# A change to a kernel

A Trainium2 kernel in raw Bass. Each change is traced through the code before it is run; then its result is given, and at the end why.

## The inputs

From the reference program:

~~~python
D_MODEL = 1024
BATCH = 1
SEQ = 512
DEPTH = 1
N_META = 16
EPS = 1e-6
D_FF = 2816
MLA_HEADS = 8
MLA_Q_RANK = 256
MLA_KV_RANK = 128
MLA_NOPE = 64
MLA_ROPE = 32
MLA_V = 64
ROPE_THETA = 10000.0
Q_BLOCK = 128
GDN_HEADS = 8
GDN_DK = 64
GDN_DV = 64
CONV_K = 4
CHUNK = 64
SPLITS = (MLA_Q_RANK, MLA_KV_RANK, MLA_ROPE,
          GDN_HEADS * GDN_DK, GDN_HEADS * GDN_DK, GDN_HEADS * GDN_DV,
          GDN_HEADS, GDN_HEADS, GDN_HEADS * GDN_DV,
          D_MODEL, D_MODEL)
D_IN = sum(SPLITS)
GDN_CONV_CH = 2 * GDN_HEADS * GDN_DK + GDN_HEADS * GDN_DV
HEAD_DIM = 64
D_MIX = D_MODEL
A_HEADS = D_MIX // 2 // HEAD_DIM
A_KV = A_HEADS // 4
B_HEADS = D_MIX // 2 // HEAD_DIM
B_KV = B_HEADS // 4
D_A = A_HEADS * HEAD_DIM
D_B = B_HEADS * HEAD_DIM
KV_A = A_KV * HEAD_DIM
KV_B = B_KV * HEAD_DIM
N_HEADS_TOTAL = A_HEADS + B_HEADS
SWA_WINDOW = 128
ATTN_BLOCK = 128
CMP_LEN = 32
CMP_STRIDE = 16
CMP_HIDDEN = 256
SEL_LEN = 64
SEL_TOPK = 16
NSA_WINDOW = 512
NSA_Q_CHUNK = 32
def setup_inputs(seed=0):
    out = dict(first_inputs(seed))
    for name, value in second_inputs(seed + 1).items():
        if name != "x":
            out[name + "_2"] = value
    return out
def setup_inputs(seed=0):
    import zlib
    import numpy as np
    out = dict(_drawn_inputs(seed))
    spreads = {}
    factors = {'ffn1_norm': 5.821,
     'mix_norm': 4.563,
     'q_norm': 8.0,
     'kv_norm': 8.0,
     'gdn_norm': 7.908,
     'ffn2_norm': 7.483,
     'final_norm': 2.902,
     'b_ada_2': 8.0,
     'norm_gain_2': 5.818,
     'b_nsa_gate_2': 8.0,
     'q_gain_a_2': 8.0,
     'k_gain_a_2': 8.0,
     'sinks_2': 49.783,
     'q_gain_b_2': 8.0,
     'k_gain_cmp_2': 8.0,
     'k_gain_sel_2': 8.0,
     'k_gain_win_2': 8.0,
     'cmp_pos_k_2': 8.0,
     'cmp_pos_v_2': 3.282,
     'w_cmp_k1_2': 5.766,
     'w_cmp_k2_2': 5.322,
     'rel_bias_2': 4.322}
    for name, (base, spread) in spreads.items():
        noise = np.random.default_rng([zlib.crc32(name.encode()), seed]).standard_normal(out[name].shape)
        drawn = base * np.exp(spread * noise) if base else spread * noise
        out[name] = __import__('jax').numpy.asarray(drawn.astype(out[name].dtype))
    for name, factor in factors.items():
        out[name] = (out[name] * factor).astype(out[name].dtype)
    return out
~~~

## The kernel

This version passes the check below. Parts that the changes do not touch are left out, as marked.

~~~python
import math
from contextlib import ExitStack
import numpy as np
import concourse.bass as bass
from concourse import mybir
P = 128
D_MODEL, SEQ, N_META, D_FF = 1024, 512, 16, 2816
EPS = 1e-6
KD = D_MODEL // P
T1 = N_META + SEQ
HT = T1 // 2
NH = 8
FJ = D_FF // P
FH = FJ // 2
QT = SEQ // P
CH = 64
# ... lines 17 to 51 left out
for _name, _c in [("ident", 128), ("ones", 128), ("bones", 128), ("cos", T1), ("sin", T1),
                  ("mA", 256), ("mB", 256), ("cneg", 4 * NCMP), ("c01", 4 * NCMP), ("i64", CH),
                  ("mlater", CH), ("hs", 4 * NH), ("hm", 64), ("lvl", LEVELS * CH), ("sel", 4 * 128),
# ... lines 55 to 59 left out
def build(nc, io):
# ... lines 61 to 66 left out
    def at(name, shape, dtype, off):
        return nc.alloc_sbuf_tensor_at(name, shape, dtype, offset=off)
# ... lines 69 to 73 left out
    def place(name, shape, dtype=f32):
# ... lines 75 to 77 left out
        return at(name, shape, dtype, off)
# ... lines 79 to 86 left out
    MOD = place("MOD", [P, 24])
    CST = place("CST", [P, 8])
# ... lines 89 to 91 left out
    NSINK = place("NSINK", [P, NH])
# ... lines 93 to 96 left out
    def region(start, *items):
        off, out = start, []
        for name, shape, dtype in items:
            out.append(at(name, shape, dtype, off))
# ... lines 101 to 107 left out
    RSTD, SQ, _ = region(a_u, ("RSTD", [P, T1], f32), ("SQ", [P, KD, T1], f32))
    _, _, GH, GL, TANH, SILU, GF, ADA, SILUC, JUNK, SILUT, _ = region(
# ... lines 110 to 113 left out
    GHS, GLS, _ = region(a_u + size([P, T1]) + size([P, 48]), ("GHS", [P, FH, SEQ], f32r), ("GLS", [P, FH, SEQ], f32r))
# ... lines 115 to 119 left out
    RQ, RK, _ = region(a_u + 8 * size([P, T1]) + size([P, 3, T1]), ("RQ", [P, T1], f32), ("RK", [P, T1], f32))
# ... lines 121 to 129 left out
    CHM, _ = region(a_qk, ("CHM", [P, 2, P], f32r))
# ... lines 131 to 134 left out
    GSQ, _ = region(a_tr - size([P, 8, T1]), ("GSQ", [P, 8, T1], f32))
    TR, a_prc = region(a_tr, ("TR", [40, 4, NROW], f32))
    EU, _ = region(a_tr, ("EU", U3, f32))
    PRC, GPB, _ = region(a_prc, ("PRC", [P, 12, NROW], f32), ("GPB", [P, NU], f32))
# ... lines 139 to 145 left out
    VTANH, _ = region(arena + 2 * size(U3), ("VTANH", [P, 4, T1], f32))
# ... lines 147 to 150 left out
    VN, _ = region(a_qk + 3 * size(U3), ("VN", [P, 2, 4, CH], f32))
    UL2, UH2, _ = region(a_prc + 12 * size([P, NROW]) - 2 * size([P, KD, SEQ]), ("UL2", [P, KD, SEQ], f32r),
                         ("UH2", [P, KD, SEQ], f32r))
    GOH, GOL, OSQ, OR, ZT, _ = region(
# ... lines 155 to 159 left out
    P2, VT, DT, OC, a_oc = region(
        a_v, ("P2", [P, 21, SEQ], f32), ("VT", [P, QT, TOKEN_COLS], f32),
        ("DT", [P, 16, 256], f32), ("OC", [P, QT, SEQ], f32))
    W1K, _ = region(a_v + 13 * size([P, SEQ]), ("W1K", [P, 16, 256], f32))
    W1V, _ = region(a_oc - size([P, QT, SEQ]) - size([P, 16, 256]), ("W1V", [P, 16, 256], f32))
    XP, _ = region(a_oc - size([P, QT, SEQ]), ("XP", [P, 2, 16, 64], f32))
    HTN, HCT, _ = region(a_oc, ("HTN", [P, 256], f32), ("HCT", [P, 256], f32))
    CPT, _ = region(a_oc, ("CPT", [NCMP, 2, NH, P], f32))
# ... lines 168 to 171 left out
    KSQ, KRS, _ = region(a_psq, ("KSQ", [P, 32], f32), ("KRS", [P, 32], f32))
    PSQ, PRS = (TAB[:, TABS[x]:TABS[x] + 2 * SEQ].rearrange("p (a b) -> p a b", a=2) for x in ("cos", "lvl"))
    CPB, _ = region(a_v, ("CPB", [P, 4 * NH, NCMP], f32))
    YH, YL, _ = region(arena, ("YH", [P, KD, SEQ], f32r), ("YL", [P, KD, SEQ], f32r))
    PB2, PTS2, NM2, RS2, RI2, NMF, YW, _ = region(
        a_oc, ("PB2", [P, 2, 2, SEQ], f32), ("PTS2", [P, 2, 2, SEQ], f32), ("NM2", [P, 12 * NH], f32),
        ("RS2", [P, 12 * NH], f32), ("RI2", [P, 12 * NH], f32), ("NMF", [P, 2, 16], f32),
        ("YW", [P, SEQ], f32))
    OB, YF, _ = region(a_v, ("OB", [P, SEQ], f32), ("YF", [P, SEQ], f32))
    DSB = KEEP[:, 0:SEQ]
    RIX = PSQ[:, 0, :]
    PS = ctx.enter_context(nc.psum_tensor("PS", [P, 8, 512], f32))
# ... lines 184 to 217 left out
    def load_h(eng, i):
        ks = slice(i * KD // 2, (i + 1) * KD // 2)
# ... lines 220 to 242 left out
    s_ps, max_rdy, exp_rdy = sem("scores_in_psum"), sem("max_ready"), sem("exp_ready")
# ... lines 244 to 284 left out
    U0, I0, G0 = 4 * NH, 4 * QT, QT
# ... lines 286 to 296 left out
    def stream(eng, name, body, straight=False, first=0):
        n0, count = START[name], COUNT[name]
        at_ = ORDER.index(name)
        after = chunk_width(ORDER[at_ + 1], 0) if at_ + 1 < len(ORDER) else 0
        head = 2 if n0 == 0 else first
# ... lines 302 to 309 left out
        if trips > 1:
# ... lines 311 to 315 left out
            done = head + 2 * trips
        else:
            done = head
        for j in range(done, count):
# ... lines 320 to 331 left out
    def runs(b):
        out, r = [], 0
        while r < UB:
            t, n = divmod(b * UB + r, NCH)
            m = min(UB - r, NCH - n)
            out.append((t, n, m, r))
            r += m
        return out
    R8, A8, B8 = slice(32, 32 + NH), slice(64, 64 + NH), slice(96, 96 + NH)
# ... lines 341 to 343 left out
    def pieces(w):
        return [(0, w, 0)] if w <= 512 else [(0, HT, 512 - HT), (HT, HT, 0)]
    def head_pairs():
        out = []
        for qi in range(QT):
            for b, kind in enumerate(("A", "sel", "win")):
                for j in range(4):
                    first = max(qi - 1, 0) if kind == "A" else 0
                    w = P * (qi + 1 - first)
                    out.append(dict(qi=qi, b=b, kind=kind, j=j, first=first, w=w, near=min(w, 2 * P),
# ... lines 354 to 359 stand in the diff
    def scored(i, p):
        return 2 * i + p + 1 if i < WIDE else WIDE + i + 1
    def scores(i, p, a, b):
        x = LATENT[i]
        if x["n"] > SEQ:
            return PS[:, 2 * p:2 * p + 2, :].rearrange("p a b -> p (a b)")[:, a:b]
        return PS[:, 2 * (i % 2) + p, a:b]
    block = ctx.enter_context(nc.Block())
    @block.sync
    def _(sp):
# ... lines 370 to 389 left out
        def spread_rows():
# ... lines 391 to 394 left out
            for i, (t, landed) in enumerate(((EU, kx_ld), (QX, qx_ld))):
# ... lines 396 to 399 left out
                                 bass.AP(io["rows"].tensor, (NH * i + p) * NROW, [[0, CH], [2 * NROW, 4], [1, NROW]]))\
# ... lines 401 to 416 left out
    def _(pool):
# ... lines 418 to 427 left out
        for h in (2, 6, 3, 7):
            rows = slice(32 * (h % 4), 32 * (h % 4) + 32)
# ... lines 430 to 465 left out
        pool.dma_start(DT[:, :, :], bass.AP(io["rev"].tensor, 127, [[383, P], [P * 384, 16], [1, 256]]))\
# ... lines 467 to 471 left out
        def gated(y, f, qi, ys):
            sl = slice(P * qi, P * (qi + 1))
            G2(tiles4(y[:, :]), tiles4(y[:, :]), P2[:, 13 + f:17 + f, sl], ALU.mult).then_inc(ot_f, 1)
            pool.wait_ge(ot_hi, G0 + ys)
            G2(YL[:, f:f + 4, sl], tiles4(y[:, :]), YH[:, f:f + 4, sl].bitcast(f32), ALU.subtract).then_inc(ot_lo, 1)
        for qi in range(QT):
# ... lines 478 to 489 left out
    def _(pe):
        mm = nc.tensor.matmul
        def mm3(out, slot, c, hi, lo, first, last, w=P):
            mm(out, WHI[:, slot, c:c + w], hi, start=first, stop=False)
            mm(out, WLO[:, slot, c:c + w], hi, start=False, stop=False)
            return mm(out, WHI[:, slot, c:c + w], lo, start=False, stop=last)
        def square_sums(v):
            c0, w = NORMS[v]
            if v in SUMMED:
                turn, wide = SUMMED[v]
                pe.wait_ge(acc_rdy, sum(1 + KD // SUMMED[x][1] for x in (1, 3, 4)[:turn + 1]))
                for b, (a, n, c) in enumerate(pieces(w)):
# ... lines 502 to 516 left out
        def ffn(f, c0, w):
            hi, lo = parts(3 * f)
            gh, gl = hidden(f)
            for half in range(2):
                def up(n, j, turn, slot, nxt):
# ... lines 522 to 527 left out
                    for k in range(KD):
# ... lines 529 to 533 left out
                        for which in range(2):
                            for b, (a, m, c) in enumerate(pieces(w)):
# ... lines 536 to 539 left out
                def down(n, j, turn, slot, nxt):
                    pe.wait_ge(lo_rdy, n + 2)
                    pe.wait_ge(evac, n - 1)
                    for k in range(FH):
                        pe.wait_ge(gl_rdy, (2 * f + half) * FH + k + 1)
                        for b, (a, m, c) in enumerate(pieces(w)):
# ... lines 546 to 550 left out
                stream(pe, f"f{f + 1}u{half}", up, first=2)
# ... lines 552 to 564 left out
        def project(v, inside=None):
            c0, w = NORMS[v]
            hi, lo = parts(v)
            def body(n, j, turn, slot, nxt):
# ... lines 569 to 572 left out
                for k in range(KD):
# ... lines 574 to 580 left out
                    for t in range(2):
                        for b, (a, m, c) in enumerate(pieces(w)):
# ... lines 583 to 601 left out
        def up_key(t, b0):
            for b, (a, m) in enumerate(spans(0, T1)):
# ... lines 604 to 618 left out
        for b, (a, m) in enumerate(spans(0, T1)):
# ... lines 620 to 640 left out
        def per_token(part):
# ... lines 642 to 648 left out
            else:
                for t in range(4):
                    last = mm(PS[:, 7, P + NCH * t:P + NCH * (t + 1)],
                              TAB[R8, TABS["sel"] + t * P:TABS["sel"] + (t + 1) * P],
                              RW[R8, 2, CH - 1:NROW:CH], start=True, stop=True)
                last.then_inc(gp_ps, 1)
        def cvu(group, u, p):
            t, n = divmod(u, NCH)
            return PRC[CH * p:CH * (p + 1), 4 * group + t, n * CH:(n + 1) * CH]
        def qk_products(b):
            for r in range(UB):
                u = b * UB + r
                for p in range(2):
                    rows = slice(CH * p, CH * (p + 1))
# ... lines 663 to 669 left out
        def v_transposes(b):
# ... lines 671 to 675 left out
            for r in range(UB):
                u = b * UB + r
                for p in range(2):
                    rows = slice(CH * p, CH * (p + 1))
# ... lines 680 to 682 left out
        def latent_attention():
            n = len(LATENT)
            for i in range(n + 3):
                if i < n:
                    x, s = LATENT[i], i % 2
                    if i == WIDE:
                        pe.wait_ge(exp_rdy, 2 * WIDE - 1)
                    elif i > WIDE:
                        pe.wait_ge(exp_rdy, 2 * (i - 1))
                    for p in range(2):
                        h = x["j"] + 4 * p
                        if 0 < i < WIDE:
                            pe.wait_ge(exp_rdy, 2 * (i - 1) + p + 1)
# ... lines 696 to 712 left out
                if 0 <= i - 2 < n:
                    x, s = LATENT[i - 2], i % 2
                    for p in range(2):
                        pe.wait_ge(exp_rdy, 2 * (i - 2) + p + 1)
# ... lines 717 to 748 left out
                        for j in range(4):
                            last = mm(PS[:, 6, P * j:P * (j + 1)], VM[:, 0, P * j:P * (j + 1)], PTM[:, :],
                                      start=False, stop=j == 3)
                    last.then_inc(pv_done, 1)
                if 0 <= i - 2 < n and LATENT[i - 2]["last"]:
                    g = LATENT[i - 2]["g"]
                    pe.wait_ge(ri_rdy, g + 1)
                    pe.wait_ge(pt_rdy, i - 1)
                    for j in range(4):
                        for p in range(2):
                            f = RI1[:, NH * g + 2 * j + p:NH * g + 2 * j + p + 1].to_broadcast([P, CH])
# ... lines 760 to 794 stand in the diff
                    for j in range(4):
# ... lines 796 to 813 stand in the diff
        pe.wait_ge(k_act, 2)
        pe.wait_ge(px_d, 4)
        latent_attention()
        def un(t, u, p):
            return t[CH * p:CH * (p + 1), u, :]
        def half_columns(bank, r, p, lv):
            return PS[CH * p:CH * (p + 1), bank, r * CH // 2:(r + 1) * CH // 2].rearrange("p (g s) -> p g s", s=1 << lv)
        pe.wait_ge(pt_rdy, len(LATENT))
        pe.wait_ge(pc_rdy1, len(LATENT))
        for b in range(1, NB):
# ... lines 824 to 832 left out
        for g in range(NB // SIDE):
            for lv in range(LEVELS):
                for x in range(SIDE):
# ... lines 836 to 845 left out
                    for r in range(UB):
                        u = (SIDE * g + x) * UB + r
                        for p in range(2):
                            rows = slice(CH * p, CH * (p + 1))
# ... lines 850 to 856 left out
                for x in range(SIDE if lv else 0):
# ... lines 858 to 861 left out
                    for r in range(UB):
                        u = b * UB + r
                        for p in range(2):
                            rows = slice(CH * p, CH * (p + 1))
# ... lines 866 to 871 left out
            for x in range(SIDE):
# ... lines 873 to 875 left out
                for r in range(UB):
                    u = b * UB + r
                    for p in range(2):
                        rows = slice(CH * p, CH * (p + 1))
# ... lines 880 to 886 left out
        for n in range(NCH):
            pe.wait_ge(st_rdy, n + 1)
            def tiles(t, p, a):
                return slice(CH * p, CH * (p + 1)), t * NCH + n, slice(CH * a, CH * (a + 1))
# ... lines 891 to 922 left out
        def merge(n, j, turn, slot, nxt):
# ... lines 924 to 930 left out
            else:
                pe.wait_ge(gol_rdy, 2)
                for t, (hi, lo) in enumerate(((OTH, OTL), (GOH, GOL))):
# ... lines 934 to 957 left out
        for c in range(2):
            s = (n + c) % 2
            pe.wait_ge(lo_rdy, n + c + 2)
            for kk in range(4):
                k = 4 * c + kk
                pe.wait_ge(ul_rdy, KD * ROUND[5] + k + 1)
                wc = slice(kk * TOKEN_COLS, (kk + 1) * TOKEN_COLS)
# ... lines 965 to 971 left out
        def compress_hidden():
            pe.wait_ge(xp_rdy, 2)
            pe.wait_ge(w1_ld, 48)
            for lp in range(16):
                for kv, w1 in enumerate((W1K, W1V)):
# ... lines 977 to 997 left out
        def compressed_scores():
            pe.wait_ge(kc_rdy, 1)
            pe.wait_ge(n_n, 2)
            for qi in range(QT):
                for h in range(NH):
                    rows = slice(CH * (h // 4), CH * (h // 4) + CH)
                    c = NCMP * (4 * qi + h % 4)
                    last = mm(PS[:, 6 + h // 4, c:c + NCMP], P2[rows, 2 + h % 4, P * qi:P * (qi + 1)],
# ... lines 1006 to 1085 left out
    def _(act):
        A = nc.scalar.activation
# ... lines 1088 to 1096 left out
        def rstd(out, sums, d, scale=1.0, eps=0):
            chain(A(out, sums, ACT.Ln, bias=CST[0:out.shape[0], eps:eps + 1], scale=scale / d))
            return A(out, out, ACT.Exp, scale=-0.5)
        def ready_for_rstd():
            chain(A(CST[:, 3:4], EPS_AP, ACT.Ln))
        def row_factors(v):
            c0, w = NORMS[v]
            act.wait_ge(ss_done, TURN[v])
            if v == 0:
                r = RSTD[:, :].rearrange("p (b e n) -> p e b n", b=2, e=2)
                for e in range(2):
                    last = A(r[:, e, :, :], PS[:, e:4:2, e * HT:e * HT + T1 // 4], ACT.Ln, bias=CST[:, 0:1],
                             scale=1.0 / D_MODEL)
                chain(last)
                A(RSTD[:, :], RSTD[:, :], ACT.Exp, scale=-0.5).then_inc(rstd_rdy, 1)
                return
            rstd(factors(v)[:, c0:c0 + w], psum(SUMS[v], w), D_MODEL, eps=1 if v == 4 else 0).then_inc(rstd_rdy, 1)
        def high(v, k):
            c0, w = NORMS[v]
            A(parts(v)[0][:, k, 0:w], H[:, k, c0:c0 + w], ACT.Identity, scale=col(GAIN[v], k))\
                .then_inc(uh_rdy, 1)
        def ffn(f, c0, w):
            for half in range(2):
                m0 = f * FJ + half * FH - START[f"f{f + 1}u{half}"]
                def up(n, j, turn, slot, nxt):
# ... lines 1122 to 1129 left out
                    A(TANH[:, slot, 0:w], SILU[:, slot, 0:w], ACT.Tanh, scale=0.5).then_inc(tanh_rdy, 1)
# ... lines 1131 to 1139 left out
                stream(act, f"f{f + 1}u{half}", up, first=2)
# ... lines 1141 to 1162 left out
        A(SILUT[:, :], SILUC[:, :], ACT.Tanh, scale=0.5).then_inc(ct_rdy, 1)
        ready_for_rstd()
        ffn(0, 0, T1)
        def conv_tanh(c):
            for t in (2 * c - 4, 2 * c - 3):
# ... lines 1168 to 1170 left out
                A(CTT[:, t % 2, :], CT[:, t % 2, :], ACT.Tanh, scale=0.5).then_inc(cv_t, 1)
# ... lines 1172 to 1175 left out
        def latents(j):
# ... lines 1177 to 1180 left out
            if j == 4:
                act.wait_ge(gt_d, 1)
                A(TR[R8, 2:4, :], TR[R8, 2:4, :], ACT.Exp).then_inc(gt_a, 1)
                A(CST[R8, 2:3], COL[R8, COLS["alog"]:COLS["alog"] + 1], ACT.Exp).then_inc(gt_a, 1)
                act.wait_ge(gt_a, 2)
                A(TR[R8, 2:4, :], TR[R8, 2:4, :], ACT.Ln, bias=1.0).then_inc(gt_a, 1)
# ... lines 1187 to 1209 left out
        scale = -float(96) ** -0.5
        def copy_query(i, t):
            act.wait_ge(uq_ps, 4 + i + 1)
            for p in range(2):
                A(QH[0:CH, 2 * t + p, :], PS[CH * p:CH * (p + 1), 4 + t, 0:SEQ], ACT.Copy,
                  scale=scale).then_inc(q_act, 1)
# ... lines 1216 to 1224 left out
        for i, rows in enumerate((R8, A8)):
            A(RW[R8, i, PAD:].rearrange("p (b n) -> p b n", b=2), PS[rows, 4:6, 0:HT], ACT.Ln,
              bias=CST[rows, 4 + i:5 + i], scale=64.0 if i == 0 else 1.0).then_inc(l_r, 1)
        chain(A(CST[:, 3:4], EPS_AP, ACT.Exp))
# ... lines 1229 to 1231 left out
        def decayed_keys(b):
            act.wait_ge(pr_rdy, 2 * b + 1 if b else 2)
            for r in range(UB):
                u = b * UB + r
                last = A(KDEC[:, u, :], PS[:, 3 * (b % 2) + 2, r * CH:(r + 1) * CH], ACT.Copy, scale=GPA[:, 4, u:u + 1])
            last.then_inc(kd_rdy, 1)
        def latent_attention():
            n = len(LATENT)
            for i in range(n + 4):
                if 0 <= i - 1 < n:
                    x = LATENT[i - 1]
                    act.wait_ge(exp_rdy, 2 * i)
# ... lines 1244 to 1254 left out
                if i < n:
                    x, s = LATENT[i], i % 2
                    for p in range(2):
                        c = 2 * i + p
                        act.wait_ge(max_rdy, c + 1)
                        A(PB1[:, s, p, 0:x["n"]], scores(i, p, 0, x["n"]), ACT.Exp, bias=NM1[:, c:c + 1],
                          scale=-1.0, accum_out=RS1[:, c:c + 1]).then_inc(exp_rdy, 1)
                if i == n + 1:
                    act.wait_ge(cv_c, 12)
                    A(VTANH[:, :, :], PRC[:, 8:12, PAD:], ACT.Tanh, scale=0.5).then_inc(cv_t, 4)
# ... lines 1265 to 1272 left out
                if i in (6, 10):
                    t0 = 8 if i == 6 else 10
                    act.wait_ge(cv_c, t0)
                    for t in (t0, t0 + 1):
                        A(CT1[:, t - t0, :], PRC[:, t, PAD - 3:PAD - 3 + T1], ACT.Copy,
                          scale=col("conv", 4 * t)).then_inc(cv_m, 1)
                if i == 6:
                    act.wait_ge(gt_d, 8)
                    A(GPB[:, :], GPA[:, 3, :], ACT.Exp).then_inc(gp_x, 1)
                    A(GPA[:, 1:3, :], GPA[:, 1:3, :], ACT.Exp).then_inc(gp_x, 1)
                    A(GPA[:, 4, :], GPA[:, 4, :], ACT.Exp).then_inc(gp_x, 1)
                if 7 <= i < 7 + NB:
                    b = i - 7
                    act.wait_ge(px_d, 11 + b)
                    A(units(EU, b), units(EU, b), ACT.Exp).then_inc(eu_a, 1)
                if 11 <= i < 11 + NB:
                    b = i - 11
                    act.wait_ge(px_d, 29 + b)
                    A(units(IX, b), units(IX, b), ACT.Exp).then_inc(it_a, 1)
                if 0 <= i - 4 < n and LATENT[i - 4]["last"]:
                    qi = LATENT[i - 4]["qi"]
                    act.wait_ge(ot_f, LATENT[i - 4]["g"] + 1)
# ... lines 1295 to 1336 stand in the diff
                    y = YF if x["kind"] == "A" else OB
                    A(YH[:, f:f + 4, P * x["qi"]:P * (x["qi"] + 1)],
                      y[:, :].rearrange("p (f q) -> p f q", f=4), ACT.Copy).then_inc(ot_hi, 1)
        latent_attention()
        for b in range(1, NB):
            decayed_keys(b)
        A(GB[:, :, :], QX[:, :, :], ACT.Exp).then_inc(gq_rdy, 1)
        n = START["z"]
        hi_part(n, n % 2, n // 2, WIDTH["z"])
        for g in range(NB // SIDE):
# ... lines 1347 to 1361 left out
        def z_tanh(c):
            act.wait_ge(evac, START["z"] + c + 1)
            A(OSQ[:, 2 * c:2 * c + 2, :], ZT[:, 2 * c:2 * c + 2, :], ACT.Tanh, scale=0.5).then_inc(zt_rdy, 1)
# ... lines 1365 to 1369 left out
        for t, b in ((0, 2), (2, 6)):
            last = A(OR[:, t:t + 2, :], PS[:, b:b + 2, 0:SEQ], ACT.Ln, bias=CST[:, 0:1], scale=1.0 / CH)
        chain(last)
        A(OR[:, :, :], OR[:, :, :], ACT.Exp, scale=-0.5).then_inc(or_rdy, 1)
# ... lines 1374 to 1376 left out
        def merge(n, j, turn, slot, nxt):
# ... lines 1378 to 1381 left out
            if slot == 1:
                act.wait_ge(evac, n)
                A(TG[:, :, :], TG[:, :, :], ACT.Tanh, scale=0.5).then_inc(tg_rdy, 1)
# ... lines 1385 to 1387 left out
        stream(act, "mg", merge, first=2)
# ... lines 1389 to 1399 left out
        for k in range(KD):
            act.wait_ge(uf_rdy, k + 1)
            A(UHS[:, k, :], SQ[:, k, N_META:T1], ACT.Identity, bias=MOD[:, k:k + 1]).then_inc(uh_rdy, 1)
        act.wait_ge(rev_st, 32)
        row_factors(5)
        def head_squares(c):
# ... lines 1406 to 1409 left out
            A(PSQ[:, 0:w, :], P2[:, 2 * c + 2:2 * c + 2 + w, :], ACT.Square).then_inc(n_sq, 1)
# ... lines 1411 to 1416 left out
        def gate_tanh(c):
# ... lines 1418 to 1423 left out
            A((PRS if c % 2 else PSQ)[:, a:a + w, :], P2[:, 2 * c + a:2 * c + a + w, :], ACT.Tanh, scale=0.5).then_inc(z_t, 1)
        def value_places():
            act.wait_ge(evac, START["wi"] + 1)
            for g in range(2):
                rows = slice(CH * g, CH * (g + 1))
                A(XC[0:CH, 1, g, :], P2[rows, 1, :], ACT.Copy)
                last = A(XC[CH:P, 1, g, 0:SEQ - 1], P2[rows, 1, 1:SEQ], ACT.Copy)
            last.then_inc(xv_rdy, 1)
        def compress_tanh():
            act.wait_ge(hc_ps, 1)
            A(HTN[:, :], PS[:, 6, 0:256], ACT.Tanh, scale=0.5).then_inc(hc_t, 1)
# ... lines 1435 to 1439 left out
        def compressed_exp():
            act.wait_ge(cs_z, 1)
            A(CPB[:, :, :], CPB[:, :, :], ACT.Exp).then_inc(cs_e, 1)
# ... lines 1443 to 1448 left out
        def compressed_copy(qi):
            act.wait_ge(co_ps, qi + 1)
            A(OC[:, qi, :], PS[:, 2 + qi % 2, :], ACT.Copy, scale=0.5).then_inc(co_rdy, 1)
        def into_heads(n, j, turn, slot, nxt):
            next_hi(n, turn, slot, nxt)
            if j == 0:
                act.wait_ge(bg_d, 1)
                A(GATE[:, :, :], GATE[:, :, :], ACT.Tanh, scale=0.5).then_inc(bg_a, 1)
# ... lines 1457 to 1489 left out
    def _(dve):
        V = nc.vector
# ... lines 1492 to 1523 left out
        def ada(m, slot, turn):
# ... lines 1525 to 1527 left out
            STT(JUNK[:, :], ADA[:, slot, :], 0.5, SILUC[:, :], ALU.mult, ALU.mult,
                accum_out=MOD[:, bass.ds(m, 1)] if not isinstance(m, int) else MOD[:, m:m + 1])\
                .then_inc(ada_used, 1)
        def ffn(f, c0, w):
            gh, gl = hidden(f)
            for half in range(2):
# ... lines 1534 to 1579 left out
                stream(dve, f"f{f + 1}u{half}", up, first=2 if n0 == START["f1u0"] else 0)
# ... lines 1581 to 1749 left out
        scale = -float(96) ** -0.5
# ... lines 1751 to 1753 left out
        for r in range(2):
            STT(ROT[:, r, :], PS[:, r, 0:SEQ], scale, cos[:, N_META:T1], ALU.mult, ALU.mult)
            last = STT(ROT[:, 2 + r, :], PS[:, 2 + r, 0:SEQ], scale, sin[:, N_META:T1], ALU.mult, ALU.mult)
        last.then_inc(rot_rdy, 1)
        dve.wait_ge(rot_rdy, 1)
        for h in (0, 4, 1, 5):
            rows = slice(32 * (h % 4), 32 * (h % 4) + 32)
            last = TT(QH[CH:96, h, :], ROT[rows, h // 4, :], ROT[rows, 2 + h // 4, :], ALU.add)
        chain(last)
        for i, t in enumerate((1, 0, 3)):
# ... lines 1764 to 1771 left out
        def meta_latents():
            for i, c in enumerate((CHI, CLO)):
# ... lines 1774 to 1810 left out
        def latent_attention():
            n = len(LATENT)
            for i in range(n + 6):
                if i < n:
                    x, s = LATENT[i], i % 2
                    w = x["n"]
                    def minima(p):
# ... lines 1818 to 1820 left out
                        V.tensor_tensor_reduce(z, z, tab("mB", P, 2 * P), 1.0, NMF1[:, c:c + 1], ALU.add, ALU.min,
                                               NM1[:, c:c + 1]).then_inc(max_rdy, 1)
# ... lines 1823 to 1838 left out
                if 0 <= i - 1 < n and LATENT[i - 1]["last"]:
                    g = LATENT[i - 1]["g"]
                    sums = RS1[:, NH * g:NH * (g + 1)]
                    dve.wait_ge(exp_rdy, 2 * i)
# ... lines 1843 to 1859 left out
                if 0 <= i - 5 < n and LATENT[i - 5]["last"]:
                    qi = LATENT[i - 5]["qi"]
                    sl = slice(P * qi, P * (qi + 1))
                    dve.wait_ge(ot_hi, LATENT[i - 5]["g"] + 1)
                    TT(OTL[:, 0:4, sl], OTF1[:, :].rearrange("p (f q) -> p f q", f=4),
                       OTH[:, 0:4, sl].bitcast(f32), ALU.subtract).then_inc(ot_lo, 1)
                if i >= n + 2 and i < n + 4:
                    delta_products(i - n - 2)
                if 0 <= i - 3 < n and LATENT[i - 3]["last"]:
                    g = LATENT[i - 3]["g"]
                    dve.wait_ge(pv_done, i - 2)
                    dve.wait_ge(den_rdy, g + 1)
                    TT(OTF1[:, :], PS[:, 6, :], DSB1[:, :], ALU.mult).then_inc(o_free, 1)
# ... lines 1873 to 1885 stand in the diff
                        V.tensor_reduce(NMF[:, :, fars], PS[:, 2 - 2 * s:4 - 2 * s, 0:w - near], AX.X, ALU.min)\
                            .then_inc(far_rdy, 1)
# ... lines 1888 to 1903 stand in the diff
                           NM2[:, NH * g:NH * (g + 1)].rearrange("p (j a) -> p j a", a=2),
# ... lines 1905 to 1915 stand in the diff
                        V.reciprocal(ri, rs).then_inc(ri_rdy, 1)
                    else:
                        chain(V.reciprocal(ri, rs))
                        gate = GATE[:, qi, :].rearrange("p (a j b) -> p b j a", a=2, j=4)[:, x["b"], :, :]
# ... lines 1920 to 1926 stand in the diff
                    V.tensor_copy(PTS2[:, i % 2, 1, 0:w], PS[:, 5, 0:w]).then_inc(pc_rdy1, 1)
                if i == n + 4:
# ... lines 1929 to 1936 stand in the diff
                    if x["kind"] == "A" and qi:
                        dve.wait_ge(ot_lo, G0 + 2 * qi - 1)
                    if x["kind"] == "sel" and qi:
                        dve.wait_ge(ot_lo, G0 + 2 * qi)
                    out = dict(A=YF, sel=OB, win=YW)[x["kind"]]
                    TT(out[:, :], PS[:, 6, :], DSB, ALU.mult).then_inc(o_free, 1)
                    if i == n + 2:
                        dve.wait_ge(o_free, G0 + g + 1)
                        dve.wait_ge(ob_rdy, 2 * qi + 1)
                        TT(OB[:, :], OB[:, :], YW[:, :], ALU.add).then_inc(ob_rdy, 1)
                        dve.wait_ge(ob_rdy, 2 * qi + 2)
                        TT(tiles4(OB[:, :]), tiles4(OB[:, :]), P2[:, 17:21, P * qi:P * (qi + 1)], ALU.mult)\
# ... lines 1949 to 2031 left out
        def delta_normed(c):
            sl = slice(2 * c, 2 * c + 2)
            STT(OR[:, sl, :], pair_rows(TTT)[:, sl, PAD + N_META:], col("gdn"), OR[:, sl, :], ALU.mult, ALU.mult)\
                .then_inc(dve_chain, 1)
            chain.n += 1
        def delta_gated(c):
            sl = slice(2 * c, 2 * c + 2)
            dve.wait_ge(zt_rdy, c + 1)
            chain(STT(ZT[:, sl, :], OSQ[:, sl, :], 1.0, ZT[:, sl, :], ALU.add, ALU.mult))
            STT(OR[:, sl, :], OR[:, sl, :], 0.5, ZT[:, sl, :], ALU.mult, ALU.mult).then_inc(gof_rdy, 1)
        def delta_low(c):
            sl = slice(2 * c, 2 * c + 2)
            dve.wait_ge(goh_rdy, c + 1)
            TT(GOL[:, sl, :], OR[:, sl, :], GOH[:, sl, :].bitcast(f32), ALU.subtract).then_inc(gol_rdy, 1)
# ... lines 2046 to 2075 left out
        stream(dve, "mg", merge, first=2)
# ... lines 2077 to 2089 left out
        tokens = slice(N_META, T1)
# ... lines 2091 to 2105 left out
        def head_norms(c):
            dve.wait_ge(n_r, c + 1)
            for t in range(2 if c < 5 else 1):
                last = STT(P2[:, 2 * c + 2 + t, :], P2[:, 2 * c + 2 + t, :], col(gains[2 * c + t]), PRS[:, t, :],
                           ALU.mult, ALU.mult)
            last.then_inc(n_n, 1)
        def gate_silu(c):
            dve.wait_ge(z_t, c - 5)
            a, w = (1, 1) if c == 6 else (0, 1 if c == 10 else 2)
            z = P2[:, 2 * c + a:2 * c + a + w, :]
            STT(z, (PRS if c % 2 else PSQ)[:, a:a + w, :], 1.0, z, ALU.add, ALU.mult).then_inc(z_s, 1)
        def key_places():
            dve.wait_ge(evac, START["wi"] + 1)
            for g in range(2):
                rows = slice(CH * g, CH * (g + 1))
                V.tensor_copy(XC[0:CH, 0, g, :], P2[rows, 0, :])
                last = V.tensor_copy(XC[CH:P, 0, g, 0:SEQ - 1], P2[rows, 0, 1:SEQ])
# ... lines 2123 to 2166 left out
        def compressed_softmax():
# ... lines 2168 to 2176 left out
            for g in range(2):
                rows = slice(16 * g, 16 * g + 16)
# ... lines 2179 to 2183 left out
        def bias_tiles():
            dve.wait_ge(dt_ld, 32)
            for h in range(NH):
                TT(DT[:, h, :], DT[:, h, :], tab("mA", 0, 256), ALU.add)
                last = STT(DT[:, 8 + h, :], DT[:, 8 + h, :], B31[:, 8 + h:9 + h], tab("mB", 0, 256),
# ... lines 2189 to 2191 left out
        def into_heads(n, j, turn, slot, nxt):
            into(n, j, turn, slot, nxt)
            if j == 0:
                dve.wait_ge(bg_a, 1)
                chain(TS(GATE[:, :, :], GATE[:, :, :], 1.0, 0.5, ALU.add, ALU.mult))
                chain(TS(NSINK[:, :], col("sink", 0, 8), -1.0, None, ALU.mult))
# ... lines 2198 to 2224 left out
        into = project(P2, SEQ, 2, inside=inside)
# ... lines 2226 to 2229 left out
        V.tensor_copy(VT[:, :, :], PS[:, 4:8, 0:TOKEN_COLS]).then_inc(evac, 1)
        dve.wait_ge(evac, n + 2)
        TT(GATE[:, :, :], VT[:, :, 384:408], col("bg", 0, 24).unsqueeze(1).to_broadcast([P, QT, 24]),
# ... lines 2233 to 2238 left out
        V.tensor_copy(P2[:, 20, :], PS[:, 4 * (n % 2), 0:SEQ]).then_inc(evac, 1)
# ... lines 2240 to 2255 left out
def tables():
# ... lines 2257 to 2290 left out
    sel = np.zeros((72, 4 * P), np.float32)
    for h in range(NH):
        sel[h, P * (h // 2) + CH * (h % 2):P * (h // 2) + CH * (h % 2 + 1)] = 1
    sel[32:40] = sel[64:72] = sel[0:8]
    put("sel", sel)
# ... lines 2296 to 2305 left out
def pairs(t):
# ... lines 2307 to 2310 left out
def lay_out(x):
# ... lines 2312 to 2315 left out
    for f in (1, 2):
        g, u, d = (tiled(x[f"ffn{f}_w_{n}"][0]) for n in ("gate", "up", "down"))
        for half in range(2):
            js = slice(half * FH, (half + 1) * FH)
# ... lines 2320 to 2326 left out
    a["w1"] = pairs(tiled(np.concatenate([w[:, 0:384], misc, w[:, 416:1952]], axis=1)))
    a["z"] = pairs(tiled(w[:, 1968:2480]))
# ... lines 2329 to 2341 left out
    a["wo"] = pairs(tiled(x["w_out"][0]))
    w = x["w_in_2"][0]
    at = np.cumsum([0, 512, 128, 128, 512, 512, 128, 128, 128, 128, 128, 128, 512, 24])
    qa, ka, va, za, qb, kc, vc, ks, vs, kw, vw, zb, gb = (w[:, at[i]:at[i + 1]] for i in range(13))
# ... lines 2346 to 2348 left out
    a["wi"], a["wt"] = pairs(t[:20]), t[20:21]
# ... lines 2350 to 2352 left out
    a["wo2"] = pairs(tiled(np.concatenate([by_pairs(wo[0:512]), by_pairs(wo[512:1024])], axis=0)))
# ... lines 2354 to 2377 left out
def program(nc, shapes):
    io = {n: nc.dram_tensor("in_" + n, s, mybir.dt.float32, kind="ExternalInput").ap()
          for n, s in shapes.items()}
    io["rev"] = nc.dram_tensor("rev", [16, P, 384], mybir.dt.float32).ap()
    io["rows"] = nc.dram_tensor("rows", [2, NH, NCH * CH], mybir.dt.float32).ap()
    io["rev0"] = nc.dram_tensor("rev0", [16], mybir.dt.float32).ap()
    io["out"] = nc.dram_tensor("out", [KD, P, SEQ], mybir.dt.float32, kind="ExternalOutput").ap()
# ... lines 2385 to 2394 left out
~~~

## The check

Each version is built for the chip and then run in the instruction-level simulator with its race detector on. The run must end, and the outputs must be finite and agree with the reference within bounds. A version can fail by a data race, a semaphore race, a deadlock, NaN or inf, wrong values, a read of memory that it has not written, or a refusal by the build. The simulator fills memory that was never written with NaN and refuses most reads of bytes that still belong to an earlier tile. The race detector takes semaphore waits and drains, with what follows from them, as order. Queue order serves between TensorE's matmuls and transposes, except in the row-tile case below; on another engine it does not order a compute instruction's write after an earlier compute instruction's read, whatever the distance. It also counts as data races, when nothing orders them, two engines on one PSUM bank and 32-partition quadrant, reads included; two matmuls from different row tiles of one tiling mode into one bank and quadrant; and two Pool instructions in which different Q7 cores both read or both write the same 16 partitions, the cores being counted from each operand's start partition. A wait on an engine's compute instruction covers its earlier compute instructions. Most reads of SBUF or PSUM bytes last written under another tensor's name are refused, padding included.

## Change 1, to the kernel above

~~~diff
--- before.py
+++ after.py
@@ -354,6 +354,15 @@
                                     group=3 * qi + b, last=j == 3))
         return out
     PAIRS = head_pairs()
+    def pair_steps():
+        out, k = [], 0
+        while k < len(PAIRS):
+            x = PAIRS[k]
+            m = SEQ // x["w"] if x["w"] <= 2 * P else 1
+            out.append(dict(x, pairs=PAIRS[k:k + m], m=m, at=k, done=k + m, last=PAIRS[k + m - 1]["last"]))
+            k += m
+        return out
+    STEPS = pair_steps()
     LATENT = [dict(g=g, qi=QT - 1 - g, j=j, w=P * (QT - g), n=N_META + P * (QT - g), last=j == 3)
               for g in range(QT) for j in range(4)]
     WIDE = sum(x["n"] > SEQ for x in LATENT)
@@ -760,35 +769,36 @@
                             last = mm(PS[CH * p:CH * (p + 1), 7, P * j:P * (j + 1)], f, IDENT, start=True, stop=True)
                     last.then_inc(den_ps, 1)
         def pair_attention():
-            n = len(PAIRS)
+            n = len(STEPS)
             for i in range(n + 3):
                 if i < n:
-                    x, s = PAIRS[i], i % 2
+                    x, s = STEPS[i], i % 2
                     if i >= 2:
-                        pe.wait_ge(exp_rdy, U0 + 2 * (i - 1))
+                        pe.wait_ge(exp_rdy, U0 + 2 * STEPS[i - 2]["done"])
                     elif i == 1:
                         pe.wait_ge(evac, START["wo2"])
-                    for c in range(0, x["w"], 256):
-                        m = min(256, x["w"] - c)
-                        for p in range(2):
-                            rows = slice(CH * p, CH * (p + 1))
-                            a = P * x["first"] + c
-                            q = 6 + x["j"] if x["kind"] == "A" else 2 + x["j"]
-                            last = mm(PS[:, 2 - 2 * s + p, c:c + m], P2[rows, q, P * x["qi"]:P * (x["qi"] + 1)],
-                                      P2[rows, 10 + x["b"], a:a + m], start=True, stop=True)
+                    for e, y in enumerate(x["pairs"]):
+                        for c in range(0, x["w"], 256):
+                            m = min(256, x["w"] - c)
+                            for p in range(2):
+                                rows = slice(CH * p, CH * (p + 1))
+                                a, o = P * x["first"] + c, e * x["w"] + c
+                                q = 6 + y["j"] if x["kind"] == "A" else 2 + y["j"]
+                                last = mm(PS[:, 2 - 2 * s + p, o:o + m], P2[rows, q, P * x["qi"]:P * (x["qi"] + 1)],
+                                          P2[rows, 10 + x["b"], a:a + m], start=True, stop=True)
                     last.then_inc(s_ps, 1)
                 if 0 <= i - 2 < n:
-                    x, s = PAIRS[i - 2], i % 2
+                    x, s = STEPS[i - 2], i % 2
                     for p in range(2):
-                        pe.wait_ge(exp_rdy, U0 + 2 * (i - 2) + p + 1)
+                        pe.wait_ge(exp_rdy, U0 + 2 * x["at"] + x["m"] * (p + 1))
                         if i >= 3:
                             pe.wait_ge((pt_rdy, pc_rdy1)[p], I0 + i - 2)
-                        for t in range(x["w"] // P):
+                        for t in range(x["m"] * x["w"] // P):
                             last = nc.tensor.transpose(PS[:, 4 + p, t * P:(t + 1) * P],
                                                        PB2[:, s, p, t * P:(t + 1) * P], IDENT)
                         last.then_inc(pt_ps, 1)
-                if 0 <= i - 2 < n and PAIRS[i - 2]["last"]:
-                    g = PAIRS[i - 2]["group"]
+                if 0 <= i - 2 < n and STEPS[i - 2]["last"]:
+                    g = STEPS[i - 2]["group"]
                     pe.wait_ge(rx_rdy, g + 1)
                     if g:
                         pe.wait_ge(den_rdy, G0 + g)
@@ -796,18 +806,20 @@
                         last = nc.tensor.transpose(PS[:, 7, P * j:P * (j + 1)], RIX[:, P * j:P * (j + 1)], IDENT)
                     last.then_inc(den_ps, 1)
                 if 0 <= i - 3 < n:
-                    x, s = PAIRS[i - 3], (i - 3) % 2
+                    x, s = STEPS[i - 3], (i - 3) % 2
                     pe.wait_ge(pt_rdy, I0 + i - 2)
                     pe.wait_ge(pc_rdy1, I0 + i - 2)
                     if x["j"] == 0 and x["group"]:
                         pe.wait_ge(o_free, G0 + x["group"])
                     tiles_ = x["w"] // P
-                    for t in range(tiles_):
-                        for p in range(2):
-                            rows = slice(CH * p, CH * (p + 1))
-                            v = VT[:, x["first"] + t, P * x["b"] + CH * p:P * x["b"] + CH * (p + 1)]
-                            last = mm(PS[rows, 6, P * x["j"]:P * (x["j"] + 1)], v,
-                                      PTS2[:, s, p, t * P:(t + 1) * P], start=t == 0, stop=t == tiles_ - 1)
+                    for e, y in enumerate(x["pairs"]):
+                        for t in range(tiles_):
+                            for p in range(2):
+                                rows = slice(CH * p, CH * (p + 1))
+                                v = VT[:, x["first"] + t, P * x["b"] + CH * p:P * x["b"] + CH * (p + 1)]
+                                o = (e * tiles_ + t) * P
+                                last = mm(PS[rows, 6, P * y["j"]:P * (y["j"] + 1)], v,
+                                          PTS2[:, s, p, o:o + P], start=t == 0, stop=t == tiles_ - 1)
                     last.then_inc(pv_done, 1)
         pe.wait_ge(kr_rdy, NH)
         pe.wait_ge(kv_rdy, 6)
@@ -1295,42 +1307,44 @@
                     A(OTH[:, 0:4, P * qi:P * (qi + 1)], OTF1[:, :].rearrange("p (f q) -> p f q", f=4),
                       ACT.Copy).then_inc(ot_hi, 1)
         def pair_attention():
-            n = len(PAIRS)
+            n = len(STEPS)
             ys = 0
             for i in range(n + 5):
-                if 0 <= i - 2 < n and PAIRS[i - 2]["last"]:
-                    g = PAIRS[i - 2]["group"]
+                if 0 <= i - 2 < n and STEPS[i - 2]["last"]:
+                    g = STEPS[i - 2]["group"]
                     act.wait_ge(ri_rdy, G0 + g + 1)
                     if g:
                         act.wait_ge(den_ps, G0 + g)
                     A(RIX.rearrange("q (c d) -> q c d", c=NH), along(RI2[:, NH * g:NH * (g + 1)], NH), ACT.Copy)\
                         .then_inc(rx_rdy, 1)
                 if 0 <= i - 2 < n:
-                    w = PAIRS[i - 2]["w"]
+                    w = STEPS[i - 2]["m"] * STEPS[i - 2]["w"]
                     act.wait_ge(pt_ps, U0 + 2 * (i - 2) + 1)
                     if i >= 4:
                         act.wait_ge(pv_done, I0 + i - 3)
                     A(PTS2[:, i % 2, 0, 0:w], PS[:, 4, 0:w], ACT.Copy).then_inc(pt_rdy, 1)
-                if 0 <= i - 2 < n and PAIRS[i - 2]["last"]:
-                    g = PAIRS[i - 2]["group"]
+                if 0 <= i - 2 < n and STEPS[i - 2]["last"]:
+                    g = STEPS[i - 2]["group"]
                     act.wait_ge(den_ps, G0 + g + 1)
                     if g:
                         act.wait_ge(o_free, G0 + g)
                     A(DSB, PS[:, 7, :], ACT.Copy, scale=0.5).then_inc(den_rdy, 1)
                 if i < n:
-                    x, s = PAIRS[i], i % 2
+                    x, s = STEPS[i], i % 2
                     for p in range(2):
-                        c = NH * x["group"] + 2 * x["j"] + p
-                        act.wait_ge(max_rdy, U0 + 2 * i + p + 1)
                         if i >= 2:
                             act.wait_ge(pt_ps, U0 + 2 * (i - 2) + p + 1)
-                        A(PB2[:, s, p, 0:x["w"]], PS[:, 2 - 2 * s + p, 0:x["w"]], ACT.Exp, bias=NM2[:, c:c + 1],
-                          scale=-1.0, accum_out=RS2[:, c:c + 1]).then_inc(exp_rdy, 1)
+                        for e, y in enumerate(x["pairs"]):
+                            c = NH * x["group"] + 2 * y["j"] + p
+                            sl = slice(e * x["w"], (e + 1) * x["w"])
+                            act.wait_ge(max_rdy, U0 + 2 * x["at"] + x["m"] * p + e + 1)
+                            A(PB2[:, s, p, sl], PS[:, 2 - 2 * s + p, sl], ACT.Exp, bias=NM2[:, c:c + 1],
+                              scale=-1.0, accum_out=RS2[:, c:c + 1]).then_inc(exp_rdy, 1)
                     if x["last"] and x["kind"] == "A":
                         act.wait_ge(sink_s, x["qi"] + 1)
                         A(SNK[:, 8:16], SNK[:, 0:8], ACT.Exp).then_inc(sink_e, 1)
-                if 0 <= i - 4 < n and PAIRS[i - 4]["last"] and PAIRS[i - 4]["kind"] != "sel":
-                    x = PAIRS[i - 4]
+                if 0 <= i - 4 < n and STEPS[i - 4]["last"] and STEPS[i - 4]["kind"] != "sel":
+                    x = STEPS[i - 4]
                     ys += 1
                     f = 0 if x["kind"] == "A" else 4
                     act.wait_ge(ot_f, G0 + ys)
@@ -1873,13 +1887,13 @@
                     dve.wait_ge(o_free, g + 1)
                     dve.sem_inc(ot_f, 1)
         def pair_attention():
-            n = len(PAIRS)
+            n = len(STEPS)
             fars = 0
             def tiles4(ap):
                 return ap.rearrange("p (f q) -> p f q", f=4)
             for i in range(n + 6):
                 if i < n:
-                    x, s = PAIRS[i], i % 2
+                    x, s = STEPS[i], i % 2
                     w, near = x["w"], x["near"]
                     dve.wait_ge(s_ps, I0 + WIDE + i + 1)
                     if w > near:
@@ -1888,16 +1902,17 @@
                         fars += 1
                         dve.wait_ge(far_rdy, I0 + WIDE + fars)
                     for p in range(2):
-                        h = x["j"] + 4 * p
-                        c = NH * x["group"] + 2 * x["j"] + p
-                        z = PS[:, 2 - 2 * s + p, w - near:w]
-                        first = NSINK[:, h:h + 1] if x["kind"] == "A" else NMF[:, p, fars - 1:fars] if w > near else 3.0e38
-                        bias = DT[:, (h if x["kind"] == "A" else 8 + h), 2 * P - near:2 * P]
-                        V.tensor_tensor_reduce(z, z, bias, 1.0, first, ALU.add, ALU.min, NM2[:, c:c + 1])\
-                            .then_inc(max_rdy, 1)
+                        for e, y in enumerate(x["pairs"]):
+                            h = y["j"] + 4 * p
+                            c = NH * x["group"] + 2 * y["j"] + p
+                            z = PS[:, 2 - 2 * s + p, (e + 1) * w - near:(e + 1) * w]
+                            first = NSINK[:, h:h + 1] if x["kind"] == "A" else NMF[:, p, fars - 1:fars] if w > near else 3.0e38
+                            bias = DT[:, (h if x["kind"] == "A" else 8 + h), 2 * P - near:2 * P]
+                            V.tensor_tensor_reduce(z, z, bias, 1.0, first, ALU.add, ALU.min, NM2[:, c:c + 1])\
+                                .then_inc(max_rdy, 1)
                     if x["last"] and x["kind"] == "A":
                         g = x["group"]
-                        dve.wait_ge(max_rdy, U0 + 2 * i + 2)
+                        dve.wait_ge(max_rdy, U0 + 2 * x["done"])
                         if x["qi"] > 0:
                             dve.wait_ge(sink_e, x["qi"])
                         TT(SNK[:, 0:8].rearrange("p (j a) -> p j a", a=2),
@@ -1905,11 +1920,11 @@
                            col("sink", 0, 8).rearrange("p (a j) -> p j a", a=2), ALU.add).then_inc(sink_s, 1)
                 if i < 2:
                     gate_silu(9 + i)
-                if 0 <= i - 1 < n and PAIRS[i - 1]["last"]:
-                    x = PAIRS[i - 1]
+                if 0 <= i - 1 < n and STEPS[i - 1]["last"]:
+                    x = STEPS[i - 1]
                     g, qi = x["group"], x["qi"]
                     rs, ri = RS2[:, NH * g:NH * (g + 1)], RI2[:, NH * g:NH * (g + 1)]
-                    dve.wait_ge(exp_rdy, U0 + 2 * i)
+                    dve.wait_ge(exp_rdy, U0 + 2 * x["done"])
                     if x["kind"] == "A":
                         dve.wait_ge(sink_e, qi + 1)
                         chain(TT(rs, rs, SNK[:, 8:16], ALU.add))
@@ -1920,7 +1935,7 @@
                         ri = ri.rearrange("p (j a) -> p j a", a=2)
                         TT(ri, ri, gate, ALU.mult).then_inc(ri_rdy, 1)
                 if 0 <= i - 2 < n:
-                    w = PAIRS[i - 2]["w"]
+                    w = STEPS[i - 2]["m"] * STEPS[i - 2]["w"]
                     dve.wait_ge(pt_ps, U0 + 2 * (i - 2) + 2)
                     if i >= 4:
                         dve.wait_ge(pv_done, I0 + i - 3)
@@ -1929,8 +1944,8 @@
                     dve.wait_ge(ot_hi, G0 + 2 * QT)
                     sl = slice(P * (QT - 1), SEQ)
                     TT(YL[:, 4:8, sl], tiles4(OB[:, :]), YH[:, 4:8, sl].bitcast(f32), ALU.subtract).then_inc(ot_lo, 1)
-                if 0 <= i - 3 < n and PAIRS[i - 3]["last"]:
-                    x = PAIRS[i - 3]
+                if 0 <= i - 3 < n and STEPS[i - 3]["last"]:
+                    x = STEPS[i - 3]
                     g, qi = x["group"], x["qi"]
                     dve.wait_ge(pv_done, I0 + i - 2)
                     dve.wait_ge(den_rdy, G0 + g + 1)
~~~

### Trace

1. Hunks in order.
 - STEPS added: adjacent pairs of one group are packed when w <= 256, with m = 512 // w and fields `at`, `done`, `last`.
 - PE: scores go to banks 2-2s+p at column e*w, transposes go to banks 4+p, PV goes to bank 6; exp_rdy waits are counted in pairs, and s_ps, pt_ps, pv_done in steps.
 - ACT: RIX, PTS2 and DSB per step; exp per pair e, with a max_rdy wait per pair.
 - DVE: minima per (p, e) in banks 2-2s+p; the sink wait and the exp_rdy wait use `done`; the PTS2 width is m*w; the final multiply is per step.

2. STEPS by hand. For qi=0, w=128 and m=4, so A, sel and win are one step each: steps 0, 1, 2. For qi=1, w=256 and m=2, so six steps, 3 to 8. For qi=2 and 3, A has w=256 and two steps, while sel and win have w=384 or 512 and m=1, four steps each. That is 3+6+10+10 = 29 steps over 48 pairs. Each group holds four pairs and m divides 4, so no step straddles groups. m*w is at most 512, one bank, and PB2 and PTS2 rows are 512 wide. Shapes hold.

3. Do the counts agree? U0=32, I0=16, G0=4. Step 0 adds 8 to max_rdy and 8 to exp_rdy, and PE at i=2 waits for U0+2*4=40. Step 3 has at=12, done=14: exp_rdy runs from 57 to 60, and its transposes wait for 32+24+2*(p+1), 58 and 60. The last step has at=47, done=48, ending at 128. DVE and ACT both go p outer, e inner, so the value 2*at+m*p+e+1 names the right minimum. s_ps, pt_ps, pt_rdy and pv_done move once (pt_ps twice) per step on all sides. far_rdy moves only where w > near, where m=1. The arithmetic is sound.

4. Can groups of one step deadlock? Take win0, step 2. ACT at i=4 waits at the DSB copy for o_free G0+2, which is sel0, multiplied by DVE at i=4. That needs PV of step 1 (PE i=4, after rx_rdy 3 from ACT's earlier RIX copy in i=4) and den_rdy of sel0 (ACT i=3). DVE reaches that multiply after s_ps of step 4, whose scores need exp_rdy of step 2, and after exp_rdy of step 3, both from earlier ACT trips. No cycle among the printed lines. A1 ends at step 4, so DVE at i=7 waits for ot_lo G0+1, whose high part ACT copies at i=4; that too goes forward. Part of Pool's loop is left out, so its waits cannot be followed.

5. RIX is `PSQ[:, 0, :]`, and its first write moves up to i=2. Does gate_silu(10) still read PSQ then? It runs on DVE at i=1, before that trip's `then_inc(ri_rdy, 1)` for group 0, and ACT's RIX copy waits for ri_rdy G0+1. The wait covers the earlier read, so this order holds.

6. PE writes. In a score step, p picks both the row tile and the bank, so no two row tiles meet in one bank. Each score matmul is start and stop, so a cleared bit on neighbouring columns harms nothing. In bank 6 the e loop finishes one accumulation before the next starts, and p takes rows 0-63 or 64-127, different quadrants. The Trainium skill's PSUM page says that first_mm clears bits, not data, so finished columns survive.

7. Now the score bank itself between DVE and ACT. DVE issues, for step 0, p=0:
`z = PS[:, 2 - 2 * s + p, (e + 1) * w - near:(e + 1) * w]`, read and written in place, in bank 2, columns 0:128, then 128:256, 256:384, 384:512, each with `.then_inc(max_rdy, 1)`.
ACT waits:
`act.wait_ge(max_rdy, U0 + 2 * x["at"] + x["m"] * p + e + 1)`, which for e=0 is 33, then reads `PS[:, 2 - 2 * s + p, sl]`, bank 2, columns 0:128.
Is the second minimum ordered with that read? max_rdy reaches 33 when the first minimum completes. The second, still to run or running on DVE, reads and writes bank 2, all four quadrants.

8. Look for an order. On DVE nothing stands between e=0 and e=1: no wait on exp_rdy, only the next instruction. On ACT only the max_rdy wait stands before the first exp, and the pt_ps wait exists only for i >= 2 and names the transposes of step i-2. So the exp of e=0 and the minimum of e=1 are concurrent. Columns are disjoint, but the PSUM page of the Trainium skill puts the collision at bank and quadrant, whatever the columns, and wants semaphore guards at that grain. The check counts it as a data race.

9. How was it ordered before? A bank held one pair's p, with a single minimum, and ACT waited for it; the minimum of p=1 was in the other bank. Packing m pairs into one bank removed that. The same clash recurs for e=1 and e=2 in step 0, for p=1 in bank 3, and in step 3 with m=2. Steps with m=1 are clean. Only the last e of each p is covered by its wait.

10. Remaining places. PB2 slots are guarded by pt_ps of step i-2, and scores by exp_rdy through `done`, which covers both p. PTS2 is guarded by pv_done I0+i-3. DSB is guarded by o_free G0+g. DVE's sum reads RS2 after exp_rdy 2*done. These all close.

11. Weighing: values and counts look right, and no cycle shows. The bank clash between ACT's exp of pair e and DVE's minimum of pair e+1 is unordered on every schedule and comes at the first step of the pair attention. The forecast is a data race report on PSUM bank 2 in step 0.

Verdict before the run: it fails with a data race (chance of passing: 4 in 100).

### Result

The version failed with a data race.

~~~text
PsumBankConflict: PSUM bank conflict (core 0): Activation READ(PS) and the earlier DVE WRITE(PS) both use PSUM bank 2, partitions 0-31, and nothing orders them: the earlier instruction is DVE instruction #1057 and engine Activation is only synchronized with DVE instructions through #1052.
Prior Instruction I-12937 : DVE TENSOR_TENSOR_REDUCE_ADD_MIN out=[dt.float32@PS_set+1408:[[4096, 128], [1, 128]], dt.float32@NM2_164_set+6:[[96, 128], [1, 1]]] in=[dt.float32@PS_set+1408:[[4096, 128], [1, 128]], dt.float32@DT_143_set+896:[[4096, 128], [1, 128]], dt.float32@NSINK_60_set+3:[[8, 128], [1, 1]], 1] isa_opcode=174 verify=True op_name=TENSOR_TENSOR_REDUCE_ADD_MIN rd1_en=True subdim=0 shape=CustomDveShape.TTSS imm2=0.0 row=1 perf_max=0 stateful=False 
Current Instruction I-10473 : ACT Activation wait:S[max_ready]>=33 out=[dt.float32@PB2_162_set:[[2048, 128], [1, 128]], dt.float32@RS2_165_set:[[96, 128], [1, 1]]] in=[dt.float32@PS_set+1024:[[4096, 128], [1, 128]], dt.float32@NM2_164_set:[[96, 128], [1, 1]], -1, 0] func=ActivationFunctionType.Exp  update:S[exp_ready]++1
~~~

## Trying a fix

Steps 7 to 9 found this fault. The ACT exp waiting for max_ready>=33 is step 0, p=0, e=0 in bank 2; DVE #1057 writes PS+1408, columns 384:512, the e=3 minimum. DVE is known only through #1052. The wait must count every minimum of that p.

~~~diff
--- before.py
+++ after.py
@@ -1338,5 +1338,5 @@
                             c = NH * x["group"] + 2 * y["j"] + p
                             sl = slice(e * x["w"], (e + 1) * x["w"])
-                            act.wait_ge(max_rdy, U0 + 2 * x["at"] + x["m"] * p + e + 1)
+                            act.wait_ge(max_rdy, U0 + 2 * x["at"] + x["m"] * (p + 1))
                             A(PB2[:, s, p, sl], PS[:, 2 - 2 * s + p, sl], ACT.Exp, bias=NM2[:, c:c + 1],
                               scale=-1.0, accum_out=RS2[:, c:c + 1]).then_inc(exp_rdy, 1)
~~~

For step 0 the waits become 36 and 40, so all four minima in a bank finish before its first exp; steps with m=1 keep their old counts. The DVE minima of a step wait for nothing from that step's exps, so no cycle arises. The remaining risk is a second fault the first one hid: RIX, YF and YH are now written in earlier trips, and parts of Pool's loop and of the earlier phases are not printed. Chance of passing: 86 in 100.

The patched version passed the check.

The run confirms that counting all minima of a p removes the report and that no second fault shows in the simulator; the patched version was not run on a chip. The patch cures the fault. It gives up only the overlap of one pair's exp with a later pair's minimum in the same bank, which was the collision itself; the packing into steps stays. For e > 0 the wait repeats a count already reached. The printed lines show no other place to mend.

## Why change 1 failed

The deciding rule is the check's: two engines on one PSUM bank and quadrant need an order, whatever the columns. The PSUM page of the Trainium skill agrees. In the earlier kernel each bank held one pair's p, and `act.wait_ge(max_rdy, U0 + 2 * i + p + 1)` followed the last VectorE access to it.

On a chip the harm comes when the accesses coincide: the PSUM page reports PSUM_COLLISION and mostly wrong reads for this pairing, while a write that collided only with a read landed intact.

The trace in hindsight. Steps 7 and 8 decided it; the forecast of a data race is right. The message names the minimum of e = 3, where steps 7 and 8 speak of e = 1; the same wait leaves both unordered.

Step 4 is false in "and after exp_rdy of step 3": `STEPS[3]` holds pairs 12 and 13, so its `last` is False, and VectorE makes no such wait in trip 4; that wait comes in trip 5, for step 4, with 32 + 2 * 16 = 64. The conclusion is unaffected. Step 1 is false in calling RIX, DSB and the final multiply per step: each runs only for a step whose `last` is True, so once per group.

Step 4 also left Pool's unseen waits open. The patched version, which differs only in the value of the max_rdy wait, settles that doubt for the simulator, as well as the RIX move of step 5.

To carry over. When a change packs several work items into one PSUM bank, check that each access by one engine is ordered, before or after, with every access of another engine to that bank and quadrant, not just with those to the columns of its own item. Here the exp waits for the last minimum of its bank; an order that makes the later minimum wait for the exp would also meet the rule.
